# A change to a kernel

A Trainium2 kernel in raw Bass. Each change is traced through the code before it is run; then its result is given, and at the end why.

## The inputs

From the reference program:

~~~python
D_MODEL = 1024
BATCH = 1
SEQ = 512
DEPTH = 1
CHUNK = 64
N_META = 16
N_HEADS = 8
HEAD_DIM = 64
V_HEAD_DIM = 2 * HEAD_DIM
ATT_QK = N_HEADS * 2 * HEAD_DIM
ATT_V = N_HEADS * V_HEAD_DIM
CONV_CH = D_MODEL
CONV_K = 31
D_FF = 2816
FFN_CONV_K = 3
QB = 128
NEG_INF = -1e30
IN_COLS = 2 * ATT_QK + ATT_V + 2 * CONV_CH + 2 * D_MODEL
DEPTH_2 = 2
EXPAND = 2
D_MIX = EXPAND * D_MODEL
D_CONV = D_MIX // 2
D_RET = D_MIX - D_CONV
CONV_GROUPS = 8
CONV_K_2 = 3
RET_HEADS = 8
RET_HEAD_DIM = D_RET // RET_HEADS
CHUNK_2 = 128
ROPE_BASE = 10000.0
NORM_EPS = 1e-6
IN_COLS_2 = 4 * D_CONV + 4 * D_RET
_drawn_inputs = setup_inputs
def setup_inputs(seed=0):
    out = dict(first_inputs(seed))
    for name, value in second_inputs(seed + 1).items():
        if name != "x":
            out[name + "_2"] = value
    return out
def setup_inputs(seed=0):
    import zlib
    import numpy as np
    out = dict(_drawn_inputs(seed))
    spreads = {}
    factors = {'conv_ln_b': 3.718}
    for name, (base, spread) in spreads.items():
        noise = np.random.default_rng([zlib.crc32(name.encode()), seed]).standard_normal(out[name].shape)
        drawn = base * np.exp(spread * noise) if base else spread * noise
        out[name] = __import__('jax').numpy.asarray(drawn.astype(out[name].dtype))
    for name, factor in factors.items():
        out[name] = (out[name] * factor).astype(out[name].dtype)
    return out
~~~

## The kernel

This version passes the check below. Parts that the changes do not touch are left out, as marked.

~~~python
import concourse.bass as bass
from concourse import mybir
from contextlib import ExitStack
P = 128
D = 1024
KT = D // P
SEQ = 512
META = 16
T1 = META + SEQ
ROW = 576
LOW = 256
OLD = 14
T2 = T1 - OLD
C2 = 48
CW = 256
NQT = SEQ // P
HD = 64
CHUNK = 64
TAPS = 31
# ... lines 20 to 56 left out
G_TAPS = 10
A_TAPS = TAPS - G_TAPS
W_FRONT, W_BACK = (64, 0), 64
ON_N, ON_VALUES = 16, -16
def build(nc, io, out):
# ... lines 62 to 72 left out
    with ctx:
        def sb(name, shape, dt=fp32, at=None):
            return (at or ctx).enter_context(nc.sbuf_tensor(name, shape, dt))
        def sem(name):
            return ctx.enter_context(nc.semaphore(name))
# ... lines 78 to 83 left out
        ones = sb("ones", [P, 1])
        ssum = sb("ssum", [P, T1])
# ... lines 86 to 89 left out
        pw = sb("pw", [P, 10])
# ... lines 91 to 130 left out
                sb("conv", [P, KT * (PAD + T1 + T2)], fp32, c)
# ... lines 132 to 140 left out
        with ExitStack() as c:
# ... lines 142 to 146 left out
            x_lo = sb("x_lo", [P, 16, SEQ], f32r, c)
            with ExitStack() as r:
                rk = sb("rk", [P, 2, SEQ], fp32, r)
                rq = sb("rq", [P, 2, SEQ], fp32, r)
# ... lines 151 to 169 left out
        o_rows, o_meta = rb, sq[0:META, 0]
# ... lines 171 to 173 left out
        def meta_turned(uu):
            return tr[0:META, 1 if KINDS[uu % 5] == 3 else 0, 3 * P:4 * P]
        acc = [ctx.enter_context(nc.psum_tensor(f"acc{j}", [P, 2, 512], fp32)) for j in range(2)]
        sc = ctx.enter_context(nc.psum_tensor("sc", [P, 2, 512], fp32))
# ... lines 178 to 183 stand in the diff
            w = SEQ - kb * P
            return sc[:, kb, 0:w] if kb < 2 else tr[:, 0, (kb - 2) * 256:(kb - 2) * 256 + w]
        raw_full = [sem(f"raw_full{j}") for j in range(2)]
        hi_full = [sem(f"hi_full{j}") for j in range(2)]
# ... lines 188 to 193 left out
        s = {n: sem(n) for n in (
            "h_zero pp hv pwh rp2 cbr z_silu cz_silu o_sc obw ld_vec ld_freq ld_par "
            "ld_small const_done pads_done pt_full pt_done x_full x_done lam_p lam_s lam_e lam_d "
            "lam_full lam_done pos_f pos_full pos_done trig_s trig_done h_full sq_full ss_full st_sum "
            "st_var st_pow st_bc rb_full nf_full nh_full n_full conv mean_sum mean_all mean_bc "
            "mean_full xc_full t_full su_full uh_full ul_full s_full s_max e_full sm a_full at_psum "
# ... lines 200 to 206 stand in the diff
            def load(j, b, src, first=False, kt=KT):
                if not first:
                    sp.wait_ge(ld_x[0], 16)
                    sp.wait_ge(lo_full[j], b)
                sp.dma_start(raw[j][:, 0:kt, :], src).then_inc(raw_full[j], 16)
# ... lines 212 to 215 left out
            load(0, 0, w_in[:, :, 4096:4096 + CW], first=True)
            load(1, 0, w_in[:, :, 3072:3072 + CW], first=True)
# ... lines 218 to 227 left out
            for n, c in enumerate((2048 + 3 * CW, 5120 + 3 * CW, 6144, 6144 + CW, 6144 + 2 * CW, 6144 + 3 * CW)):
# ... lines 229 to 262 left out
        def _(pool):
# ... lines 264 to 267 left out
            pool.memset(ones[:, :], 1.0).then_inc(s["const_done"], 1)
# ... lines 269 to 278 left out
            for n in order:
                src = vectors[n]
                pool.dma_start(prow[at_row[n]:at_row[n] + src.shape[0], 4, :], src).then_inc(s["ld_vec"], 16)
# ... lines 282 to 291 left out
            pool.memset(ssum[:, :], 0.0).then_inc(s["mean_all"], 1)
            pool.memset(eu[:, :, :], 1.0).then_inc(s["vm_zero"], 1)
# ... lines 294 to 326 left out
        def _(pe):
# ... lines 328 to 358 left out
            def token_sums(r, srcs, last_col):
                blocks = [q * P for q in range(NQT)] + ([last_col] if last_col else [])
# ... lines 361 to 401 left out
            for q in range(NQT + 1):
                dst = (sc, tr)[q % 2]
# ... lines 404 to 469 left out
            with pe.Fori(0, 4) as i:
                b1 = i * 2 + B_ATT + 1
                f1 = i * 4 + 2 * B_ATT + 2
                def v_block(q):
# ... lines 474 to 479 left out
                    dst = acc[0][:, q // 2, (q % 2) * CW:(q % 2 + 1) * CW] if q < NQT else acc[1][0:META, 0, 0:CW]
# ... lines 481 to 487 left out
                def fill(n):
                    for x in range(done[0], done[0] + n):
                        c, jj, k = x // (2 * KT), x // KT % 2, x % KT
                        last = tile((1, 0, 1)[c], jj, f1 + 1 + c, b1 + (c + 1) // 2, n_hi, n_lo, T1 if c == 2 else T2,
                                    part=[k], c0=0 if c == 2 else OLD)
                        if k == KT - 1:
                            last.then_inc(acc_full[jj], 1)
                    done[0] += n
                unit0 = i * UNITS
                def scores(uu):
# ... lines 498 to 511 left out
                    for m in range(2):
                        part = slice(m * HD, (m + 1) * HD)
                        if kind is None:
                            last = pe.matmul(sc[0:META, m, 0:META], qT[part, hh, 0:META], kT[part, hh, 0:META],
                                             start=True, stop=True)
                            continue
                        qs = qT[part, hh, META + kind * P:META + (kind + 1) * P]
                        keys = min(META + (kind + 1) * P, 512)
                        last = pe.matmul(sc[:, m, 0:keys], qs, kT[part, hh, 0:keys], start=True, stop=True)
# ... lines 521 to 535 left out
                def weigh(uu):
# ... lines 537 to 544 left out
                    pe.wait_ge(s["at_full"], unit0 + uu + 1)
                    n = 0 if kind is None else kind + 1
                    last = pe.matmul(tr[0:m, 1, 0:P], atm[:, 0:m], vm[:, hc], start=True, stop=n == 0)
                    for q in range(n):
                        last = pe.matmul(tr[:, 1, 0:P], at[:, q * P:(q + 1) * P], v[:, q, hc],
# ... lines 550 to 560 stand in the diff
                pe.wait_ge(s["vm_zero"], 5)
                v_block(0)
                scores(0)
                v_block(1)
                v_block(2)
                scores(1)
                v_block(3)
                v_block(4)
# ... lines 569 to 585 stand in the diff
            def g_conv(a, b):
                for x in range(a, b):
                    j, jj, k = x // (2 * KT), x // KT % 2, x % KT
                    last = tile(j, jj, 2 * B_CO - 2 + j, B_CO - 1, n_hi, n_lo, T2, part=[k], c0=OLD, on=ON_N if j else 0)
# ... lines 590 to 613 stand in the diff
            pe.wait_ge(s["mean_full"], 1)
            broadcast(ST_LN, [tr], T2 - SEQ)
            g_conv(20, 32)
            with pe.Fori(0, 2) as i:
                for j in range(2):
# ... lines 619 to 624 left out
            def feed_forward(b0, f0, g0, n, kt, first=False, last=False):
                y_hi, y_lo = (g_hi, g_lo) if last else (n_hi, n_lo)
                def up_pair(i, stats=False):
                    for x, (jj, ks) in enumerate(steps_in_turn(KT)):
# ... lines 629 to 631 left out
                        if stats and x == 3:
                            pe.wait_ge(s["ss_full"], 2 * KT)
                            token_sums(ST_FFN, [ssum], T2 - P)
# ... lines 635 to 637 left out
                if first:
                    up_pair(0, True)
                with pe.Fori(1 if first else 0, n) as i:
# ... lines 641 to 655 left out
                for c in range(2):
                    for jj in range(2):
# ... lines 658 to 665 left out
                        step.then_inc(s["ha_full"] if c == 0 else acc_full[jj], 1)
# ... lines 667 to 674 left out
            for l in range(LAYERS):
# ... lines 676 to 692 left out
                if l == 0:
                    pe.wait_ge(s["ha"], 2)
                else:
                    pe.wait_ge(s["oba"], 2)
# ... lines 697 to 702 left out
                pe.wait_ge(s["half_lo"], l + 1)
# ... lines 704 to 711 left out
                def head_pair(i, first):
                    b1, f1, e1 = b_l + i * 2, f_l + i * 4, e_l + i * 3
                    hd0 = l * 8 + i * 2
                    pe.wait_ge(lo_full[0], b1 + 2)
                    for q in range(NQT):
# ... lines 717 to 719 left out
                        for k in range(KT):
                            for p, (x, w) in enumerate(((s_lo, w_hi), (s_hi, w_hi), (s_hi, w_lo))):
# ... lines 722 to 726 left out
                        if first and q == 2:
                            pe.wait_ge(s["hsum"], l + 1)
                            token_sums(None, [ssum], 0)
                    def z_steps(a, b):
                        for x in range(a, b):
                            last = tile(1, x // KT, f1 + 3, b1 + 1, s_hi, s_lo, SEQ, part=[x % KT], e=e1 + 2)
# ... lines 733 to 745 stand in the diff
                    def retain(hh):
                        dst = ret_at(hh)
                        pe.wait_ge(s["st_full"], hd0 + hh + 1)
                        if hh == 0:
# ... lines 750 to 752 left out
                        for q in range(NQT):
                            for kb in range(q + 1):
                                c = st_at(kb) + (q - kb) * P
                                last = pe.matmul(dst[:, q * P:(q + 1) * P], st[:, c:c + P],
                                                 rv[:, kb, hh * P:(hh + 1) * P], start=kb == 0, stop=kb == q)
                        last.then_inc(s["ro_psum"], 1)
                    def turn(hh):
                        pe.wait_ge(s["retm"], hd0 + hh + 1)
                        for q in range(NQT):
                            last = pe.transpose(sc[:, hh, q * P:(q + 1) * P], rq[:, hh, q * P:(q + 1) * P], ident[:, :])
                        last.then_inc(s["turned"], 1)
                    scores_t(0)
                    z_steps(0, 2)
                    if first:
# ... lines 767 to 791 left out
                with pe.Fori(0, 3) as i:
# ... lines 793 to 796 left out
                    last.then_inc(s["wo_half"], 1)
# ... lines 798 to 800 left out
                def h_turned(q):
                    if q:
                        pe.wait_ge(s["ht_done"], q)
# ... lines 804 to 806 left out
                    last.then_inc(s["ht_psum"], 1)
                def ob_turned(q, ts):
                    for t in ts:
                        dst = tr[:, t // 4, :] if q == 2 else acc[t // 4][:, 0, :]
# ... lines 811 to 814 left out
                for c in range(2):
                    for n in range(4):
# ... lines 817 to 821 left out
                        for k in range(KT):
# ... lines 823 to 830 left out
                            if (c, n, k) == (1, 1, 5) and final:
                                pe.wait_ge(s["oba"], 4)
# ... lines 833 to 854 left out
        def _(act):
# ... lines 856 to 935 left out
            def heads(i, last):
# ... lines 937 to 942 left out
                def exps(uu, maps=(0, 1)):
# ... lines 944 to 947 left out
                    if kind is None:
                        act.activation(x3[:, :, :], sc[:, :, CHUNK:CHUNK + META], ACT.Copy).then_inc(s["x3_full"], 1)
# ... lines 950 to 958 left out
                def copy_at(uu):
# ... lines 960 to 965 left out
                    act.activation(atm[0:META, 0:m], meta_turned(uu)[:, 0:m], ACT.Copy).then_inc(s["at_full"], 1)
                def copy_o(uu):
                    hh, kind = uu // 5, KINDS[uu % 5]
                    m = META if kind is None else P
                    dst = o_meta[:, hh * P:(hh + 1) * P] if kind is None else o_rows[:, hh, kind * P:(kind + 1) * P]
# ... lines 971 to 974 left out
                act.wait_ge(s["vm_zero"], 5)
# ... lines 976 to 987 left out
                for uu in range(2, UNITS):
# ... lines 989 to 1000 left out
                    if uu in (3, 5):
                        jj = (uu - 3) // 2
                        copy_tile(jj, f1 + 1, one(ga[:, ds(i * 2 + jj, 1), :]), ACT.Tanh, scale=0.5,
                                  src=newer(jj))
# ... lines 1005 to 1012 left out
            def g_conv(j, f, t):
                for jj in range(2):
                    act.wait_ge(s["ya_full"], t + jj + 3)
                    copy_tile(jj, f, ga[:, t + jj, :], ACT.Tanh, scale=0.5, src=newer(jj))
            g_conv(1, 2 * B_CO - 3, 2)
            hi_for(1, B_CO - 1, 2 * B_CO - 1, on=ON_N)
            act.wait_ge(s["mean_bc"], 1)
            act.activation(rb[:, 1, 0:SEQ], tr[:, 0, :], ACT.Copy)
            act.activation(rb[:, 1, SEQ:T2], tr[:, 1, 0:T2 - SEQ], ACT.Copy).then_inc(s["mean_full"], 1)
            for t in range(KT):
                square(0, t, y[:, t, :], (s["xc_full"], t + 1), width=T2, first=t < 2)
            g_conv(0, 2 * B_CO - 2, 4)
# ... lines 1025 to 1032 stand in the diff
                act.wait_ge(s["t_full"], t + 1)
                if t >= 2:
                    act.wait_ge(s["ul_full"], t - 1)
                act.activation(sq[:, t % 2, 0:T2], nf[:, t % 2, 0:T2], ACT.Silu, scale=par[:, V_LW + t:V_LW + t + 1],
                               bias=par[:, V_LB + t:V_LB + t + 1]).then_inc(s["su_full"], 1)
                act.wait_ge(s["su_full"], t + 1)
                act.activation(m_hi[:, t, C2:C2 + T2], sq[:, t % 2, 0:T2], ACT.Copy).then_inc(s["uh_full"], 1)
            for i in range(2):
                for j in range(2):
# ... lines 1042 to 1044 left out
                    for jj in range(2):
                        t = i * 4 + 2 * j + jj
                        act.wait_ge(s["m_full"], t + 1)
                        act.activation(one(n_hi[:, ds(t, 1), C2:C2 + T2]), nf[:, jj, 0:T2], ACT.Copy).then_inc(s["mh_full"], 1)
            for i in range(2):
                for j in range(2):
                    b, f = i + B_WO + j, i * 2 + 2 * B_WO + j
                    hi_for(1 - j, b, f + 1)
                    for jj in range(2):
                        t = i * 4 + 2 * j + jj
                        act.wait_ge(evac[jj], f + 2)
                        act.activation(one(m_hi[:, ds(t, 1), C2:C2 + T2]), one(h[:, ds(t, 1), OLD:]), ACT.Copy,
# ... lines 1057 to 1060 left out
            def up(b0, f0, g0, n, first=False, y_hi=n_hi):
                def up_pair(i, stats=False):
# ... lines 1063 to 1077 left out
                    for jj in range(2):
                        act.wait_ge(s["g_full"], tl + jj + 1)
                        act.activation(one(y_hi[:, ds(i * 2 + jj, 1), 0:SEQ]), nf[:, jj, 0:SEQ], ACT.Copy).then_inc(s["gh_full"], 1)
# ... lines 1081 to 1092 left out
            def hi_half(jj, b, f):
                act.wait_ge(raw_full[1], b * 16 + 16)
                act.wait_ge(acc_full[jj], f)
                act.activation(split_w(w_hi, 1, 0)[:, :, jj * P:(jj + 1) * P], raw[1][:, :, jj * P:(jj + 1) * P],
                               ACT.Copy).then_inc(s["half_hi"] if jj == 0 else hi_full[1], 1)
# ... lines 1098 to 1113 left out
            def residual_half(c, jj):
                if c == 0:
                    act.wait_ge(s["ha"], jj + 1)
# ... lines 1117 to 1120 left out
                act.activation(sq[:, jj, cols], h[:, KT - 2 + jj, META + c * HALF:META + (c + 1) * HALF],
                               ACT.Square).then_inc(s["sqh"], 1)
            def project_half(l, c, jj):
                cols, t = slice(c * HALF, (c + 1) * HALF), KT - 2 + jj
                if c == 0:
                    act.wait_ge(s["ha_full"], 2 * (l + 1) + jj + 1)
# ... lines 1127 to 1129 left out
                act.activation(sq[:, jj, cols], acc[jj][:, c, cols], ACT.Square).then_inc(s["sqh"], 1)
# ... lines 1131 to 1133 left out
            for l in range(LAYERS):
# ... lines 1135 to 1137 left out
                def new_hi(c, ts):
                    for t in ts:
                        act.wait_ge(s["h_full"], l * 2 * KT + c * KT + t + 1)
                        act.activation(s_hi[:, t, c * HALF:(c + 1) * HALF],
                                       h[:, t, META + c * HALF:META + (c + 1) * HALF], ACT.Copy,
                                       scale=par[:, V_PRE + l * 8 + t:V_PRE + l * 8 + t + 1]).then_inc(s["nh_full"], 1)
                def new_sq(c, ts):
                    for t in ts:
                        act.activation(h2[:, t, c * HALF:(c + 1) * HALF],
                                       h[:, t, META + c * HALF:META + (c + 1) * HALF], ACT.Square).then_inc(s["hsq"], 1)
# ... lines 1148 to 1156 left out
                else:
# ... lines 1158 to 1160 left out
                    hi(0, b_l, (s["wo_half"], l * 4))
# ... lines 1162 to 1170 left out
                hi_half(1, b_l, f_l)
                for t in range(KT):
                    new_hi(1, [t])
                    new_sq(1, [t])
                def head_pair(i, first):
# ... lines 1176 to 1183 stand in the diff
                    def square_sums(hh):
                        act.wait_ge(s["ro_psum"], hd0 + hh + 1)
                        for q in range(NQT):
                            last = act.activation(sq[:, hh, q * P:(q + 1) * P], ret_at(hh)[:, q * P:(q + 1) * P],
                                                  ACT.Square, accum_out=es[:, hh, q:q + 1])
                        last.then_inc(s["ret"], 1)
                    if first:
                        act.wait_ge(s["st_bc"], l * LAY_BC + BC_LAY + 3)
                        act.activation(rp[:, :], tr[:, 1, :], ACT.Copy).then_inc(s["rb_full"], 1)
# ... lines 1193 to 1195 left out
                    for jj in range(2):
                        act.wait_ge(evac[jj], e_l + i * 3 + 4)
                        act.activation(rk[:, jj, :], rk[:, jj, :], ACT.Silu).then_inc(s["z_silu"], 1)
                    hi_for(1, b1 + 2, f1 + 5)
                    for hh in range(2):
                        act.wait_ge(s["ret_full"], hd0 + hh + 1)
                        act.activation(one(x_hi[:, ds(i * 2 + 8 + hh, 1), :]), nf[:, hh, 0:SEQ],
                                       ACT.Copy).then_inc(s["reth_full"], 1)
# ... lines 1204 to 1206 left out
                with act.Fori(0, 4) as i:
# ... lines 1208 to 1210 left out
                    for jj in range(2):
                        act.wait_ge(evac_b[jj], l * 8 + i + 5)
                        act.activation(cy[:, jj, :], cp[:, jj, FPAD:], ACT.Copy,
# ... lines 1214 to 1220 left out
                    for jj in range(2):
                        act.wait_ge(s["cm_full"], tc + jj + 1)
                        act.activation(one(x_hi[:, ds(i * 2 + jj, 1), :]), nf[:, jj, 0:SEQ],
                                       ACT.Copy).then_inc(s["ch_full"], 1)
# ... lines 1225 to 1234 left out
            for q in range(NQT):
                act.wait_ge(s["ht_psum"], q + 1)
                act.activation(outs[:, q, :].rearrange("p (a n) -> p a n", a=2), tr[:, :, :], ACT.Copy).then_inc(s["ht_done"], 1)
# ... lines 1238 to 1241 left out
        def _(dve):
            def lo(j, b, kt=KT, on=0):
                dve.wait_ge(hi_full[j], b + 1)
                dve.tensor_tensor(split_w(w_lo, j, on)[:, 0:kt, :], raw[j][:, 0:kt, :],
                                  split_w(w_hi, j, on)[:, 0:kt, :].bitcast(fp32),
                                  ALU.subtract).then_inc(lo_full[j], 1)
            def start_sum(n):
                dve.memset(ssum[:, :], 0.0).then_inc(s["ss_zero"], 1)
            def add_square(n, t, wait, j, width=T2):
# ... lines 1251 to 1254 left out
                dve.tensor_tensor(ssum[:, 0:width], ssum[:, 0:width], sq[:, j, 0:width],
                                  ALU.add).then_inc(s["ss_full"], 1)
            ss_now = [0]
            def mean_square(r, cols, scale, eps):
                dve.wait_ge(s["st_sum"], r + 1)
                dve.tensor_scalar(var[:, 0:cols], sc[:, 0, 0:cols], scale, eps, ALU.mult,
                                  ALU.add).then_inc(s["st_var"], 1)
            def half_mean(r, c):
                dve.wait_ge(s["st_sum"], r + 1)
                dve.tensor_scalar(var[:, 2 * c:2 * c + 2], sc[:, 0, 2 * c:2 * c + 2], 1.0 / D, 1e-6, ALU.mult,
                                  ALU.add).then_inc(s["st_var"], 1)
# ... lines 1266 to 1286 left out
            for q in range(NQT + 1):
                src = (sc, tr)[q % 2]
# ... lines 1289 to 1301 left out
            dve.tensor_copy(par[:, C_V:], acc[1][:, 1, 0:P]).then_inc(s["pv_done"], 1)
            def first_lo(n):
# ... lines 1304 to 1312 left out
            dve.tensor_scalar(sub_w[:, :], par[:, C_SUB:C_SUB + 1], 0.5 * (1.0 - LAMBDA_INIT), None, ALU.mult).then_inc(s["prep"], 1)
            def tap(t, k, before, first=False):
                src = one(u[:, ds(t, 1), k + OLD:k + T1])
                dst = one(y[:, ds(t, 1), :])
# ... lines 1317 to 1320 left out
                    dve.tensor_scalar(dst, src, w, par[:, ds(t + V_CB, 1)], ALU.mult, ALU.add).then_inc(s["conv"], 1)
# ... lines 1322 to 1352 left out
            dve.tensor_tensor(lams[:, 2:3], lams[:, 1:2], lams[:, 0:1], ALU.subtract).then_inc(s["lam_d"], 1)
            dve.wait_ge(s["lam_d"], 1)
            dve.tensor_scalar(lams[:, 3:4], lams[:, 2:3], -LAMBDA_INIT, None, ALU.add).then_inc(s["lam_d"], 2)
# ... lines 1356 to 1364 left out
            dve.tensor_copy(neg_lam[:, :], sc[:, 1, 0:1]).then_inc(s["ya_full"], 2)
            dve.wait_ge(s["ya_full"], 2)
            with dve.Fori(0, 4) as i:
# ... lines 1368 to 1372 left out
                taps = [0]
                def conv(n):
                    for m in range(taps[0], taps[0] + n):
                        tap(i * 2 + m % 2, A_TAPS - 1 - m // 2,
                            None if m < 2 else i * (2 * A_TAPS) + (8 * G_TAPS + m - 1))
                    taps[0] += n
# ... lines 1379 to 1384 left out
                for uu in range(UNITS):
# ... lines 1386 to 1391 left out
                    if kind is not None:
                        step(dve.memset(sc[0:CHUNK, :, end - CHUNK:keys], NEG))
                        if kind == 3:
                            dve.wait_ge(s["x3_full"], i * 2 + uu // 5 + 1)
                            step(dve.memset(x3[0:CHUNK, :, :], NEG))
                        settle()
                    if kind == 3:
                        step(dve.tensor_reduce(mx3[:, 0, :], sc[:, :, 0:512], AX.X, ALU.max, negate=True))
# ... lines 1400 to 1402 left out
                    else:
                        dve.tensor_reduce(mx[0:m, r, :], sc[0:m, :, 0:keys], AX.X, ALU.max,
                                          negate=True).then_inc(s["s_max"], 1)
                    conv((3, 2, 3, 3, 4)[uu % 5])
                    dve.wait_ge(s["e_full"], unit0 + uu + 1)
                    if kind == 3:
                        step(dve.tensor_tensor(eu[:, c, 0:2], eu[:, c, 0:2], eu[:, c, 2:4], ALU.add))
# ... lines 1410 to 1415 left out
                    dve.scalar_tensor_tensor(out=e[0:m, r, 0, 0:end], in0=e[0:m, r, 1, 0:end], scalar=er[0:m, r, 0:1],
                                             in1=e[0:m, r, 0, 0:end], op0=ALU.mult, op1=ALU.add).then_inc(s["a_full"], 1)
# ... lines 1418 to 1420 left out
                        lo(0, b1 + 1, on=ON_N)
                    if uu == 7:
                        lo(1, b1 + 1, on=ON_N)
                for hh in range(2):
# ... lines 1425 to 1449 stand in the diff
                for hh in range(2):
# ... lines 1451 to 1456 stand in the diff
            ss_now[0] = 1
            lo(1, B_CO - 1, on=ON_N)
            dve.wait_ge(s["mean_full"], 1)
            for t in range(KT):
                dve.tensor_tensor(y[:, t, :], y[:, t, :], rb[:, 1, 0:T2], ALU.subtract).then_inc(s["xc_full"], 1)
# ... lines 1462 to 1467 left out
            def rest_u(t):
                dve.wait_ge(s["uh_full"], t + 1)
                dve.tensor_tensor(u_lo[:, t, C2:C2 + T2], sq[:, t % 2, 0:T2], m_hi[:, t, C2:C2 + T2].bitcast(fp32),
                                  ALU.subtract).then_inc(s["ul_full"], 1)
# ... lines 1472 to 1480 left out
            for i in range(2):
                for j in range(2):
                    f = i * 2 + 2 * B_CO + j
                    lo(1 - j, i + B_CO + j)
                    for jj in range(2):
                        t = i * 4 + 2 * j + jj
                        dve.wait_ge(acc_full[jj], f + 1)
                        dve.scalar_tensor_tensor(out=nf[:, jj, 0:T2], in0=one(ga[:, ds(t, 1), :]), scalar=1.0,
                                                 in1=pair(acc[jj], T2), op0=ALU.add, op1=ALU.mult).then_inc(evac[jj], 1)
                        dve.wait_ge(evac[jj], f + 2)
                        dve.scalar_tensor_tensor(out=nf[:, jj, 0:T2], in0=nf[:, jj, 0:T2], scalar=0.5,
                                                 in1=one(oT[:, ds(t, 1), :]), op0=ALU.mult,
                                                 op1=ALU.add).then_inc(s["m_full"], 1)
                        dve.wait_ge(s["mh_full"], t + 1)
                        dve.tensor_tensor(one(n_lo[:, ds(t, 1), C2:C2 + T2]), nf[:, jj, 0:T2],
                                          one(n_hi[:, ds(t, 1), C2:C2 + T2]).bitcast(fp32), ALU.subtract).then_inc(s["m_done"], 1)
                    dve.wait_ge(s["m_done"], i * 4 + (2 * j + 2))
            def add_to_h(i, b, f):
                for j in range(2):
                    if i or j:
                        lo(1 - j, b + j)
                    for jj in range(2):
                        h_t = one(h[:, ds(i * 4 + 2 * j + jj, 1), META:])
                        dve.wait_ge(acc_full[jj], f + j + 1)
                        dve.tensor_tensor(h_t, acc[jj][:, j, :], h_t, ALU.add).then_inc(evac[jj], 1)
            with dve.Fori(0, 2) as i:
                for j in range(2):
                    b, f = i + B_WO + j, i * 2 + 2 * B_WO + j
                    lo(1 - j, b)
                    for jj in range(2):
                        h_t = one(h[:, ds(i * 4 + 2 * j + jj, 1), OLD:])
                        dve.wait_ge(acc_full[jj], f + 1)
                        dve.tensor_tensor(h_t, pair(acc[jj], T2), h_t, ALU.add).then_inc(evac[jj], 1)
                    for jj in range(2):
                        t = i * 4 + 2 * j + jj
                        dve.wait_ge(s["nh_full"], t + (KT + 1))
                        dve.scalar_tensor_tensor(out=one(m_lo[:, ds(t, 1), C2:C2 + T2]), in0=one(h[:, ds(t, 1), OLD:]),
                                                 scalar=column(t + V_FFN), in1=one(m_hi[:, ds(t, 1), C2:C2 + T2]).bitcast(fp32),
                                                 op0=ALU.mult, op1=ALU.subtract).then_inc(s["n_full"], 1)
# ... lines 1520 to 1523 left out
            def up(b0, f0, g0, n, y_hi=n_hi, y_lo=n_lo):
                lo(1, b0)
                dve.wait_ge(s["rb_full"], BC_FFN)
                with dve.Fori(0, n) as i:
                    f, tl = i * 2 + f0, i * 2 + g0
                    for j in range(2):
# ... lines 1530 to 1533 left out
                        for k in (1, 0):
                            for jj in range(2):
# ... lines 1536 to 1540 left out
                                dve.scalar_tensor_tensor(out=zy[:, c, :], in0=z[:, c, k:k + SEQ],
                                                         scalar=par[:, ds(tl + (C_FW + k * 44 + jj + j * FT), 1)],
                                                         in1=zy[:, c, :], op0=ALU.mult, op1=ALU.add).then_inc(s["ff"], 1)
# ... lines 1544 to 1554 left out
            trig = [0]
# ... lines 1556 to 1603 left out
            def add_half(c, jj):
                dve.wait_ge(*((s["ha_full"], jj + 1) if c == 0 else (acc_full[jj], 2 * B_LAY)))
                h_t = h[:, KT - 2 + jj, META + c * HALF:META + (c + 1) * HALF]
                dve.tensor_tensor(h_t, acc[jj][:, c, c * HALF:(c + 1) * HALF], h_t,
                                  ALU.add).then_inc(s["ha"] if c == 0 else evac[jj], 1)
# ... lines 1609 to 1612 left out
            for l in range(LAYERS):
# ... lines 1614 to 1618 left out
                def new_h(c, t):
# ... lines 1620 to 1632 left out
                    dve.tensor_tensor(h_t, h_t, nf[:, t % 2, cols], ALU.add).then_inc(s["h_full"], 1)
                def new_lo(c, t):
                    cols = slice(c * HALF, (c + 1) * HALF)
                    dve.wait_ge(s["nh_full"], 2 * KT + l * 2 * KT + c * KT + t + 1)
                    dve.scalar_tensor_tensor(out=s_lo[:, t, cols], in0=h[:, t, META + c * HALF:META + (c + 1) * HALF],
                                             scalar=par[:, V_PRE + l * 8 + t:V_PRE + l * 8 + t + 1],
                                             in1=s_hi[:, t, cols].bitcast(fp32), op0=ALU.mult,
                                             op1=ALU.subtract).then_inc(s["n_full"], 1)
# ... lines 1641 to 1664 left out
                def head_pair(i, first):
                    b1, f1 = b_l + i * 2, f_l + i * 4
                    hd0 = l * 8 + i * 2
                    def rotate(jj, f, dst, before, bank, read, n):
                        x, t2 = acc[jj][:, bank, :], nf[:, jj, 0:SEQ]
                        if before is not None:
                            dve.wait_ge(s["qk_full"], before)
# ... lines 1672 to 1674 left out
                        dve.tensor_tensor(dst[:, jj, :], x[:, :], cos[:, :], ALU.mult).then_inc(read[jj], 1)
                        dve.wait_ge(read[jj], n)
                        dve.tensor_tensor(dst[:, jj, :], dst[:, jj, :], t2, ALU.add).then_inc(s["qk_full"], 1)
                    def decays(hh):
                        dve.wait_ge(s["st_psum"], hd0 + hh + 1)
                        if hh == 0:
                            dve.wait_ge(s["ld_decay"], l * 64 + i * 16 + 16)
                        else:
                            dve.wait_ge(s["ro_psum"], hd0 + 1)
                        c = 0
                        for kb in range(NQT):
                            w = SEQ - kb * P
                            src = scores_at(kb)
                            last = dve.scalar_tensor_tensor(out=st[:, c:c + w], in0=src, scalar=pp2[:, kb:kb + 1],
# ... lines 1689 to 1694 stand in the diff
                    rotate(1, f1, rq, None, 0, evac, e_l + i * 3 + 2)
                    if first:
                        dve.wait_ge(s["hsq"], l * 2 * KT + 2 * KT)
                        for n in (4, 2):
                            dve.tensor_tensor(h2[:, 0:n, :], h2[:, 0:n, :], h2[:, n:2 * n, :], ALU.add).then_inc(s["hpart"], 1)
                            dve.wait_ge(s["hpart"], l * 2 + (1 if n == 4 else 2))
# ... lines 1701 to 1711 stand in the diff
                    dve.wait_ge(s["pp"], l * 4 + 4)
                    decays(0)
                    decays(1)
                    lo(0, b1 + 2)
                    dve.wait_ge(s["rb_full"], BC_LAY + l)
                    scale_z(0)
                    dve.wait_ge(s["ret"], hd0 + 2)
# ... lines 1719 to 1721 left out
                    dve.tensor_scalar(var[:, 0:8], head_ms[:, 0:8], 1.0 / P, 1e-6, ALU.mult, ALU.add).then_inc(s["st_var"], 1)
                    scale_z(1)
                    dve.wait_ge(s["st_pow"], st_l + i + 4)
                    for hh in range(2):
                        dve.tensor_tensor(rq[:, hh, :].rearrange("p (q n) -> p q n", n=P),
                                          ret_at(hh).rearrange("p (q n) -> p q n", n=P),
                                          pw[:, 4 * hh:4 * hh + 4].rearrange("p (q o) -> p q o", o=1).to_broadcast([P, NQT, P]),
                                          ALU.mult).then_inc(s["retm"], 1)
                    lo(1, b1 + 2)
                    for jj in range(2):
                        dve.wait_ge(s["z_silu"], hd0 + jj + 1)
                        dve.wait_ge(s["turned"], hd0 + jj + 1)
                        dve.tensor_tensor(nf[:, jj, 0:SEQ], sc[:, jj, :], rk[:, jj, :], ALU.mult).then_inc(s["ret_full"], 1)
                    for jj in range(2):
                        x_t = ds(i * 2 + 8 + jj, 1)
                        dve.wait_ge(s["reth_full"], hd0 + jj + 1)
                        dve.tensor_tensor(one(x_lo[:, x_t, :]), nf[:, jj, 0:SEQ], one(x_hi[:, x_t, :]).bitcast(fp32),
                                          ALU.subtract).then_inc(s["ret_done"], 1)
                    dve.wait_ge(s["ret_done"], hd0 + 2)
# ... lines 1741 to 1744 left out
                dve.memset(cp[:, :, 0:FPAD], 0.0).then_inc(s["cpad"], 1)
                dve.tensor_tensor(rb[:, 0, 0:SEQ], rp[:, :], rp[:, :], ALU.mult).then_inc(s["rp2"], 1)
                with dve.Fori(0, 4) as i:
# ... lines 1748 to 1758 left out
                    for k in (1, 0):
                        for jj in range(2):
# ... lines 1761 to 1764 left out
                            dve.scalar_tensor_tensor(out=cy[:, jj, :], in0=cp[:, jj, k:k + SEQ],
                                                     scalar=par[:, ds(l * 24 + i * 2 + (C_C2 + 8 * k + jj), 1)],
                                                     in1=cy[:, jj, :], op0=ALU.mult, op1=ALU.add).then_inc(s["cconv"], 1)
# ... lines 1768 to 1783 left out
                    for jj in range(2):
                        x_t = ds(i * 2 + jj, 1)
                        dve.wait_ge(s["ch_full"], tc + jj + 1)
                        dve.tensor_tensor(one(x_lo[:, x_t, :]), nf[:, jj, 0:SEQ], one(x_hi[:, x_t, :]).bitcast(fp32),
                                          ALU.subtract).then_inc(s["c_done"], 1)
# ... lines 1789 to 1838 left out
~~~

## The check

Each version is built for the chip and then run in the instruction-level simulator with its race detector on. The run must end, and the outputs must be finite and agree with the reference within bounds. A version can fail by a data race, a semaphore race, a deadlock, NaN or inf, wrong values, a read of memory that it has not written, or a refusal by the build. The simulator fills memory that was never written with NaN and refuses most reads of bytes that still belong to an earlier tile.

## Change 1, to the kernel above

~~~diff
--- before.py
+++ after.py
@@ -178,6 +178,7 @@
         tr = ctx.enter_context(nc.psum_tensor("tr", [P, 2, 512], fp32))
         def st_at(kb):
             return kb * SEQ - P * (kb * (kb - 1) // 2)
+        rq_hi, rq_lo, rk_hi, rk_lo = [x_lo[:, 2 * n:2 * n + 2, :] for n in range(4)]
         def ret_at(hh):
             return tr[:, 1 - hh, :]
         def scores_at(kb):
@@ -200,7 +201,7 @@
             "at_full o_psum o_full head_sq head_y ya_full m_full mh_full m_done zy0_full ff ffs_full "
             "g_full gh_full gl_full qk_full st_psum st_full ro_psum ro_full ret ret_full reth_full "
             "ret_done cy0_full cconv cm_full ch_full c_done post ld_pos o_tr o_cp ss_zero mean_v "
-            "wo_half retm ld_decay trig cpad prep turned half_hi half_lo hsq hsum x3_full gs vm_zero o_turned o_scaled s0sq ha_full ha oba sqh ht_psum ht_done ot_psum hpart ms_one xsq first_hi first_lo next_hi m_sq pv_done").split()}
+            "wo_half retm ld_decay trig cpad prep turned half_hi half_lo hsq hsum x3_full gs vm_zero o_turned o_scaled s0sq ha_full ha oba sqh ht_psum ht_done ot_psum hpart ms_one xsq first_hi first_lo next_hi m_sq pv_done qkh_full qkl_full").split()}
         block = ctx.enter_context(nc.Block())
         @block.sync
         def _(sp):
@@ -550,11 +551,12 @@
                                          start=False, stop=q == n - 1)
                     last.then_inc(s["o_psum"], 1)
                 def back():
-                    pe.wait_ge(s["o_scaled"], i * 3 + 3)
                     pe.wait_ge(s["const_done"], 4)
                     for hh in range(2):
+                        pe.wait_ge(s["o_scaled"], i * 3 + 2 * hh + 1)
                         for q in range(NQT):
                             pe.transpose(sc[:, hh, q * P:(q + 1) * P], o_rows[:, hh, q * P:(q + 1) * P], ident[:, :])
+                    for hh in range(2):
                         last = pe.transpose(tr[:, 0, hh * META:(hh + 1) * META], o_meta[:, hh * P:(hh + 1) * P],
                                             ident[0:META, 0:META])
                     last.then_inc(s["o_turned"], 1)
@@ -569,17 +571,17 @@
                 turn(0)
                 fill(2)
                 weigh(0)
-                for uu, (n0, n1) in enumerate(((2, 2), (2, 3), (5, 1), (1, 2), (1, 1), (2, 2), (2, 2), (4, 1)), 2):
+                for uu, (n0, n1) in enumerate(((2, 2), (2, 3), (5, 1), (1, 2), (1, 1), (2, 2), (2, 3), (4, 1)), 2):
                     scores(uu)
                     fill(n0)
                     turn(uu - 1)
                     fill(n1)
                     weigh(uu - 1)
-                fill(1)
+                fill(2)
                 turn(UNITS - 1)
                 fill(2)
                 weigh(UNITS - 1)
-                fill(8)
+                fill(6)
                 back()
                 fill(2)
                 assert done[0] == 3 * 2 * KT
@@ -590,24 +592,19 @@
                     if k == KT - 1:
                         last.then_inc(acc_full[jj], 1)
             pe.wait_ge(s["ya_full"], 2 * 4 + 2)
-            blocks = [q * P for q in range(NQT)] + [T2 - P]
-            for n, src in enumerate((ssum[:, 0:T2], y[:, KT - 2, :], y[:, KT - 1, :])):
-                if n == 0:
-                    pe.wait_ge(s["mean_all"], KT - 1)
-                elif n == 1:
-                    pe.wait_ge(s["conv"], 8 * G_TAPS + 8 * A_TAPS)
-                for q, c in enumerate(blocks):
-                    last = pe.matmul(sc[:, 0, q:q + 1], src[:, c:c + P], ones[:, 0:1], start=n == 0 and q == 0,
-                                     stop=n == 2 and q == NQT)
+            g_conv(0, 2)
+            pe.wait_ge(s["mean_all"], KT + 1)
+            for q, c in enumerate([q * P for q in range(NQT)] + [T2 - P]):
+                last = pe.matmul(sc[:, 0, q:q + 1], ssum[:, c:c + P], ones[:, 0:1], start=True, stop=True)
             last.then_inc(s["mean_sum"], 1)
-            g_conv(0, 2)
+            g_conv(2, 4)
             pe.wait_ge(s["mean_v"], 1)
             for q in range(NQT + 1):
                 dst = tr[:, 0, q * P:(q + 1) * P] if q < NQT else tr[:, 1, 0:T2 - SEQ]
                 rhs = ident[:, :] if q < NQT else ident[:, P - (T2 - SEQ):P]
                 last = pe.matmul(dst, var[:, q:q + 1].to_broadcast([P, P]), rhs, start=True, stop=True)
             last.then_inc(s["mean_bc"], 1)
-            g_conv(2, 17)
+            g_conv(4, 17)
             pe.wait_ge(s["ss_full"], KT)
             token_sums(ST_LN, [ssum], T2 - P)
             g_conv(17, 20)
@@ -733,13 +730,20 @@
                             if x % KT == KT - 1:
                                 last.then_inc(acc_full[x // KT], 1)
                     def scores_t(hh):
-                        if hh == 0:
+                        if not first:
+                            pe.wait_ge(s["qkl_full"], l * 12 + i * 4 + hh - 1)
+                        if hh:
+                            pe.wait_ge(s["st_full"], hd0 + 1)
+                        elif first:
                             pe.wait_ge(s["qk_full"], l * 16 + i * 4 + 4)
-                        else:
-                            pe.wait_ge(s["st_full"], hd0 + 1)
                         for kb in range(NQT):
                             w = SEQ - kb * P
                             dst = scores_at(kb)
+                            if not first and kb < NQT - 1:
+                                for p, (kx, qx) in enumerate(((rk_hi, rq_lo), (rk_hi, rq_hi), (rk_lo, rq_hi))):
+                                    last = pe.matmul(dst, kx[:, hh, kb * P:(kb + 1) * P], qx[:, hh, kb * P:SEQ],
+                                                     start=p == 0, stop=p == 2)
+                                continue
                             last = pe.matmul(dst, rk[:, hh, kb * P:(kb + 1) * P], rq[:, hh, kb * P:SEQ],
                                              start=True, stop=True)
                         last.then_inc(s["st_psum"], 1)
@@ -1025,8 +1029,8 @@
             hi_for(0, B_CO, 2 * B_CO)
             rstd(BC_LN, [tr], 1)
             for t in range(KT):
-                if t in (1, 5):
-                    jj = t // 4
+                if t in (1, 3):
+                    jj = t // 2
                     copy_tile(jj, 2 * B_CO - 1, ga[:, 6 + jj, :], ACT.Tanh, scale=0.5, src=newer(jj))
                 if t == 6:
                     hi_for(1, B_CO, 2 * B_CO + 1)
@@ -1176,8 +1180,16 @@
                     b1, f1 = b_l + i * 2, f_l + i * 4
                     hd0 = l * 8 + i * 2
                     act.dma_start(decay[:, :, :], io["decay"][ds(i * 2, 2)].rearrange("h p n -> p h n")).then_inc(s["ld_decay"], 16)
+                    def rotated_hi(dst, src, n):
+                        for jj in range(2):
+                            act.wait_ge(s["qk_full"], l * 16 + i * 4 + n + jj + 1)
+                            act.activation(dst[:, jj, :], src[:, jj, :], ACT.Copy).then_inc(s["qkh_full"], 1)
                     hi_for(0, b1 + 1, f1 + 2, on=ON_VALUES)
+                    if not first:
+                        rotated_hi(rq_hi, rq, 0)
                     hi_for(1, b1 + 1, f1 + 3)
+                    if not first:
+                        rotated_hi(rk_hi, rk, 2)
                     for jj in range(2):
                         copy_tile(jj, f1 + 2, rv[:, 2 * jj:2 * jj + 2, :].rearrange("p q n -> p (q n)"),
                                   src=acc[jj][:, 0, :])
@@ -1425,25 +1437,27 @@
                     g_t = one(ga[:, ds(i * 2 + hh, 1), :])
                     dve.wait_ge(evac[hh], f1 + 3)
                     dve.tensor_scalar(g_t, g_t, 1.0, sub_w[:, :], ALU.add, ALU.mult).then_inc(s["gs"], 1)
-                conv(7)
+                conv(5)
                 dve.wait_ge(s["o_full"], unit0 + UNITS)
                 dve.tensor_tensor(head_ms[:, :], eu[:, :, 0:1].rearrange("p u o -> p (u o)"),
                                   eu[:, :, 0:1].rearrange("p u o -> p (u o)"), ALU.mult).then_inc(s["s0sq"], 1)
                 dve.wait_ge(s["s0sq"], i + 1)
                 dve.scalar_tensor_tensor(out=var[:, :], in0=head_ms[:, :], scalar=1e-6, in1=ms[:, :], op0=ALU.mult,
                                          op1=ALU.add).then_inc(s["st_var"], 1)
-                conv(2 * A_TAPS - taps[0])
+                conv(3)
                 dve.wait_ge(s["st_pow"], i + ST_HEADS + 1)
-                dve.tensor_tensor(o_meta[:, 0:2 * P].rearrange("p (h n) -> p h n", n=P),
-                                  o_meta[:, 0:2 * P].rearrange("p (h n) -> p h n", n=P),
-                                  pw[0:META, 8:10].rearrange("p (h o) -> p h o", o=1).to_broadcast([META, 2, P]),
-                                  ALU.mult).then_inc(s["o_scaled"], 1)
                 for hh in range(2):
+                    if hh == 1:
+                        dve.tensor_tensor(o_meta[:, 0:2 * P].rearrange("p (h n) -> p h n", n=P),
+                                          o_meta[:, 0:2 * P].rearrange("p (h n) -> p h n", n=P),
+                                          pw[0:META, 8:10].rearrange("p (h o) -> p h o", o=1).to_broadcast([META, 2, P]),
+                                          ALU.mult).then_inc(s["o_scaled"], 1)
                     rows_h = o_rows[:, hh, 0:SEQ].rearrange("p (q n) -> p q n", n=P)
                     dve.tensor_tensor(rows_h, rows_h,
                                       pw[:, 4 * hh:4 * hh + 4].rearrange("p (q o) -> p q o", o=1).to_broadcast([P, NQT, P]),
                                       ALU.mult).then_inc(s["o_scaled"], 1)
                 lo(0, b1 + 2)
+                conv(2 * A_TAPS - taps[0])
                 assert steps[0] == SM_STEPS and taps[0] == 2 * A_TAPS
                 dve.wait_ge(s["gs"], i * 2 + 2)
                 dve.wait_ge(s["o_turned"], i + 1)
@@ -1451,6 +1465,9 @@
                     o_t, g_t = one(oT[:, ds(i * 2 + hh, 1), :]), one(ga[:, ds(i * 2 + hh, 1), :])
                     dve.tensor_tensor(o_t[:, 0:T2 - SEQ], tr[:, 0, hh * META + OLD:(hh + 1) * META], g_t[:, 0:T2 - SEQ], ALU.mult)
                     dve.tensor_tensor(o_t[:, T2 - SEQ:], sc[:, hh, :], g_t[:, T2 - SEQ:], ALU.mult).then_inc(s["ya_full"], 1)
+            for n in (KT - 2, KT - 1):
+                dve.wait_ge(s["mean_all"], n + 1)
+                dve.tensor_tensor(ssum[:, 0:T2], ssum[:, 0:T2], y[:, n, :], ALU.add).then_inc(s["mean_all"], 1)
             dve.wait_ge(s["mean_sum"], 1)
             dve.tensor_scalar(var[:, 0:5], sc[:, 0, 0:5], 1.0 / D, None, ALU.mult).then_inc(s["mean_v"], 1)
             start_sum(1)
@@ -1689,6 +1706,11 @@
                                                             in1=decay[:, hh, 0:w], op0=ALU.mult, op1=ALU.mult)
                             c += w
                         last.then_inc(s["st_full"], 1)
+                    def rotated_lo(dst, src, rounded, n):
+                        for jj in range(2):
+                            dve.wait_ge(s["qkh_full"], l * 12 + i * 4 + n + jj - 3)
+                            dve.tensor_tensor(dst[:, jj, :], src[:, jj, :], rounded[:, jj, :].bitcast(fp32),
+                                              ALU.subtract).then_inc(s["qkl_full"], 1)
                     rotate(0, f1, rq, None, 0, evac, e_l + i * 3 + 2)
                     if first:
                         lo(0, b1 + 1, on=ON_VALUES)
@@ -1701,11 +1723,14 @@
                         dve.tensor_tensor(ssum[:, 0:SEQ], h2[:, 0, :], h2[:, 1, :], ALU.add).then_inc(s["hsum"], 1)
                     else:
                         lo(0, b1 + 1, on=ON_VALUES)
+                        rotated_lo(rq_lo, rq, rq_hi, 0)
                     rotate(0, f1 + 1, rk, l * 16 + i * 4 + 1, 1, evac_b, l * 8 + i + 1)
                     if first:
                         mean_square(bc_l + 2, 4, 1.0 / D, 1e-6)
                     rotate(1, f1 + 1, rk, l * 16 + i * 4 + 2, 1, evac_b, l * 8 + i + 1)
                     lo(1, b1 + 1)
+                    if not first:
+                        rotated_lo(rk_lo, rk, rk_hi, 2)
                     def scale_z(jj):
                         dve.wait_ge(acc_full[jj], f1 + 4)
                         dve.tensor_tensor(rk[:, jj, :], acc[jj][:, 0, :], rp[:, :], ALU.mult).then_inc(evac[jj], 1)
~~~

### Trace

1. The diff, in order.
 - (a) `rq_hi, rq_lo, rk_hi, rk_lo` become views of `x_lo` rows 0:2, 2:4, 4:6 and 6:8.
 - (b) New semaphores `qkh_full` and `qkl_full`.
 - (c) `back()` waits on `o_scaled` per head; the meta transposes move behind both heads.
 - (d) `fill` counts change.
 - (e) The mean on PE becomes one matmul set over `ssum`; its waits on `mean_all` 7 and `conv` go, and `mean_all >= KT + 1` comes. `g_conv` ranges shift.
 - (f) `scores_t` takes three f32r products for kb 0 to 2 in later pairs.
 - (g) ACT copies gate tiles at t = 1, 3 instead of 1, 5.
 - (h) ACT gains `rotated_hi`.
 - (i) DVE reorders the head scaling and the `conv` counts.
 - (j) DVE adds `y` tiles 6 and 7 into `ssum`.
 - (k) DVE gains `rotated_lo`.

2. Views and writers (a, h, k). In the printed code the retention branch writes `x_lo` rows `i*2+8+jj`, so 8 to 15; the convolution branch writes rows 0 to 7, but only after the head pairs. Rows 0:8 are therefore free of those writers during the pairs. `rq_hi` and `rk_hi` are written by `act.activation(dst[:, jj, :], ...)`, and `rq_lo` and `rk_lo` by `rotated_lo`, both with f32r outputs as matmul operands. Whether a left-out name also covers `x_lo` is not visible.

3. Counts of the new semaphores. For l=0, i=1, `rotated_hi(rq_hi, rq, 0)` waits `qk_full` 5 and 6, and the `rk` pair 7 and 8; pair 0 gave 1 to 4, so these match. `rotated_lo` waits `qkh_full` 4+0+0-3=1, then 2, and for n=2 3 and 4. PE waits `qkl_full` 4+0-1=3 for head 0, and 4 for head 1: the third increment is `rk_lo[0]`, the fourth `rk_lo[1]`. At i=3 the last wait is 12, the layer's total; l=1 starts at 13. The plain kb=3 product reads `rk` and `rq`, which the same chain covers.

4. Could these waits form a cycle? DVE: rotate both rq, `lo(0)`, `rotated_lo(rq)`, rotate rk, `lo(1)`, `rotated_lo(rk)`. ACT: `hi_for(0)`, `rotated_hi(rq)`, `hi_for(1)`, `rotated_hi(rk)`, then the values. Each DVE wait is on an ACT item that needs only earlier DVE items, as far as the printed lines go; the body of `hi_for` is left out. Overwriting in the next trip follows `decays`, which waits `st_psum` for both heads, so PE's reads are over.

5. PSUM in (f). Widths are 512, 384 and 256; kb=2 fills `tr[:, 0, 0:256]` and kb=3 `tr[:, 0, 256:384]`. The kb=2 group closes before kb=3's `start=True` clears bits in that bank, so nothing is lost. The sum hi·lo + hi·hi + lo·hi drops only lo·lo, so the values stay close.

6. `back()` (c, i). The increments per trip are rows 0, meta, rows 1: still three. PE waits `i*3+1` for head 0 and `i*3+3` for head 1; the meta transposes come after the latter. At i=0 these are 1 and 3, at i=3 10 and 12. Head 1 being scaled while head 0 is transposed touches other rows of `o_rows`. This is ordered.

7. Fills (d). Initial 2; the loop now gives 4, 5, 6, 3, 2, 4, 5, 5 = 34; then 2+2+6+2 = 12; the total is 48 = 3*2*8. Running totals after uu=8 and 9 are 31 and 36, against 30 and 35 before. x=32, which first needs slot 1's new weights, still falls in uu=9's first fill, and x=40 in the fill after `weigh(UNITS - 1)`. No wait moves ahead of its supplier.

8. DVE `conv` counts: 2 before the unit loop, two rounds of 3+2+3+3+4 = 30, then 5, 3, and 42-40 = 2. The total of 42 agrees with the assert. The last two taps now stand after `lo(0, b1 + 2)`, just ahead of the `gs` and `o_turned` waits.

9. The mean (e, j). Pool's memset gives `mean_all` 1; the old PE wait of 7 matches six added tiles. DVE waits 7, adds tile 6 and reaches 8; waits 8, adds tile 7 and reaches 9 = KT+1, PE's wait. The chain over `ssum` is ordered. Is `y[:, 6, :]` finished when the new add reads it?

10. Writers of tiles 6 and 7 are taps at i=3: m=40 writes t=6 and m=41 writes t=7. Tap m waits for `i*42 + 80 + m - 1` on `conv`; for m=41 that is 126+80+40 = 246, which covers m=0 to 39 of this trip. The full count is 8*10 + 8*21 = 248. So nothing in the tap chain waits for the completion of m=40 or m=41. The removed PE line `pe.wait_ge(s["conv"], 8 * G_TAPS + 8 * A_TAPS)` was the printed wait for 248.

11. Does another wait close it? After the taps DVE waits `gs` 8, raised before the taps; `o_turned` 4, which PE raises after `o_scaled` 12, itself issued before the last two taps; then come four multiplies into `oT`, whose `ya_full` DVE does not await. The `mean_all >= 7` wait is met by Pool's sum over tiles 0 to 5, which needs neither tap 40 nor 41. So the first new add

`dve.tensor_tensor(ssum[:, 0:T2], ssum[:, 0:T2], y[:, n, :], ALU.add)`

reads bytes written by tap 40 with no completion wait between.

12. Does queue order on DVE suffice? The Trainium skill's VectorE page says the pipeline drain does not make a same-engine read-after-write safe and that a semaphore is needed; it also measures that one intervening op hides the stale data on the chip. Here several ops intervene, so the numbers would probably be right, but the accesses are still unordered by any semaphore. The kernel waits on its own increments for such cases: `dve.wait_ge(s["s0sq"], i + 1)` and `dve.wait_ge(s["gs"], i * 2 + 2)`. For n=7 the wait on `mean_all` 8 is met by a later DVE instruction, so that read is better covered; the n=6 read is not. Whether the end of `Fori` drains the engine is not printed.

13. Remaining places. `ssum` columns use separate one-shot matmuls, legal in one bank. ACT's earlier copy at t=3 awaits x=31, which `g_conv(20, 32)` reaches after the broadcast that `rstd` already needed, so no cycle arises. `g_conv` ranges 0-2, 2-4, 4-17, 17-20 and 20-32 are contiguous.

14. Weighing: the split scores, fills and head scaling hold on the printed lines. The one open fault is the read of `y[:, 6, :]` after tap 40 once the `conv` wait of 248 has gone. It is the same on every schedule, so the race detector should report it; the values would likely agree otherwise. The forecast is a data race on `y`, with residual doubt over a drain at the loop's end.

Verdict before the run: it fails with a data race (chance of passing: 23 in 100).

### Result

The version failed with a data race.

~~~text
RaceCondition: Single-core race (core 0)
READ(y) without proper synchronization with prior op WRITE(y) which is DVE instruction #579, but this READ is only synchronized with DVE instructions through #577.
Prior Instruction I-10498 : DVE TensorScalarPtr out=[dt.float32@y_set:R[DVE_tmp_9609][[4112, 128], [1, 514]]] in=[dt.float32@u_set:R[DVE_tmp_10503][[4464, 128], [1, 514]], dt.float32@par_set:R[DVE_tmp_10507][[640, 128], [1, 1]], dt.float32@y_set:R[DVE_tmp_9609][[4112, 128], [1, 514]]] op0=AluOpType.mult reverse0=False op1=AluOpType.add reverse1=False apply_transpose=False is_tensor_scalar_addr=False is_scalar_tensor_tensor=True is_tensor_tensor_scan=False negate_second_output=False  update:S[conv]++1
Current Instruction I-10552 : DVE TensorTensor wait:S[mean_all]>=7 out=[dt.float32@ssum_set:[[528, 128], [1, 514]]] in=[dt.float32@ssum_set:[[528, 128], [1, 514]], dt.float32@y_set+3084:[[4112, 128], [1, 514]]] op=AluOpType.add  update:S[mean_all]++1
~~~

## Trying a fix

Steps 10 and 11 found it. Instruction #579 matches tap 40 on `y[:, 6, :]`; I-10552 is the first add into `ssum`, synchronized only through #577. DVE needs `conv` at 248 before both adds; one wait there also covers tap 41 and tile 7.

~~~diff
--- before.py
+++ after.py
@@ -1466,4 +1466,5 @@
                     dve.tensor_tensor(o_t[:, 0:T2 - SEQ], tr[:, 0, hh * META + OLD:(hh + 1) * META], g_t[:, 0:T2 - SEQ], ALU.mult)
                     dve.tensor_tensor(o_t[:, T2 - SEQ:], sc[:, hh, :], g_t[:, T2 - SEQ:], ALU.mult).then_inc(s["ya_full"], 1)
+            dve.wait_ge(s["conv"], 8 * G_TAPS + 8 * A_TAPS)
             for n in (KT - 2, KT - 1):
                 dve.wait_ge(s["mean_all"], n + 1)
~~~

The count 80 + 168 = 248 is the one the old PE wait used, and every tap that supplies it is issued before the loop ends, so no cycle arises. PE then inherits the order through `mean_all` 9, and the later subtractions from `y` are covered too. The risk is a second fault behind the first: the split scores and the reuse of `x_lo` rows run only later and rest partly on left-out lines. Chance of passing: 79 in 100.

The patched version passed the check.

The run confirms that the order lost at 248 was the only fault this check finds; the patched version was not run on a chip. The patch cures it and keeps every part of the change. Tile 6's add now also awaits tap 41; a count of 247, which tap 40 supplies, would have been enough for that add. The same wait could stand inside the `n` loop, just before the first add. That the 80 counts are DVE's rests on left-out lines.

## Why change 1 failed

DVE queue order does not order a read after a write. The run's message shows this, and the Trainium skill's VectorE page agrees. Before the change, PE's wait for 248 protected the direct reads of tiles 6 and 7. That page also measured that one intervening DVE op removes the stale read. Here tap 41 and four multiplies intervene, so on that evidence only the checker objects; not run on a chip.

The trace in hindsight. The forecast was right, by the true cause. Steps 10 and 11 decided it, and both hold. Recounted, the sums hold too: fills 2+34+12 = 48, taps 2+30+5+3+2 = 42, `mean_all` 7, 8, 9, `qkl_full` 3 and 4. The result settles the doubt in steps 12 and 14: the end of the `Fori` gave no order that the checker accepts. The patched version clears, for this check, the split scores, fills and head scaling of steps 2 to 8. Step 12's view that the tile 7 read is better covered was never tested alone, since the run stopped at tile 6. Steps 2 and 4 rested partly on left-out lines, as did step 11's account of who raises `mean_all` to 7.

To carry over. When a reduction moves from one engine to the engine that produced its inputs, look up every wait deleted with the old reader and check that the new reader waits for the producer's last increments, since VectorE queue order does not supply it.
